# A change to a kernel

A Trainium2 kernel in Tile. Each change is traced through the code before it is run; then its result is given, and at the end why.

## The inputs

From the reference program:

~~~python
D_MODEL = 1024
BATCH = 1
SEQ = 1024
DEPTH = 1
CHUNK = 64
D_MIX = D_MODEL
HEAD_DIM = 64
N_HEADS_A = 8
N_HEADS_B = 8
D_A = N_HEADS_A * HEAD_DIM
D_B = N_HEADS_B * HEAD_DIM
SG_BLOCK = 128
Q_BLOCK = 128
D_FF = 2816
CONV_W = 3
EPS = 1e-6
D_IN = 2 * D_A + 3 * D_B + N_HEADS_B
DEPTH_2 = 2
GRID_W = 64
CTX_LEN = 256
A_HEADS = D_MODEL // (2 * HEAD_DIM)
A_WIDTH = A_HEADS * 2 * HEAD_DIM
A_IN_WIDTH = 4 * A_WIDTH
B_HEADS = D_MODEL // HEAD_DIM
B_KV_HEADS = 4
B_GROUP = B_HEADS // B_KV_HEADS
B_WIDTH = B_HEADS * HEAD_DIM
B_KV_WIDTH = B_KV_HEADS * HEAD_DIM
B_IN_WIDTH = 2 * B_WIDTH + 2 * B_KV_WIDTH
MIX_WIDTH = A_WIDTH
WINDOW = 128
BAND = Q_BLOCK + 2 * WINDOW
ROPE_THETA = 10000.0
NORM_EPS = 1e-6
SUBLN_EPS = 1e-5
NEG_INF = -1e30
ATTN_SCALE = HEAD_DIM ** -0.5
N_A_LAYERS = (DEPTH_2 + 1) // 2
N_B_LAYERS = DEPTH_2 // 2
_drawn_inputs = setup_inputs
def setup_inputs(seed=0):
    out = dict(first_inputs(seed))
    for name, value in second_inputs(seed + 1).items():
        if name != "x":
            out[name + "_2"] = value
    return out
def setup_inputs(seed=0):
    import zlib
    import numpy as np
    out = dict(_drawn_inputs(seed))
    spreads = {}
    factors = {'norm_mix_g': 3.295,
     'sg_ln_g': 7.86,
     'norm_ffn_g': 4.504,
     'b_conv': 4.303,
     'norm_final_g': 2.705,
     'b_mod_2': 4.468,
     'norm_g_2': 5.507,
     'a_lambda_q1_2': 7.545,
     'a_lambda_k1_2': 8.0,
     'a_subln_g_2': 7.719,
     'b_sink_2': 8.0,
     'final_g_2': 2.742}
    for name, (base, spread) in spreads.items():
        noise = np.random.default_rng([zlib.crc32(name.encode()), seed]).standard_normal(out[name].shape)
        drawn = base * np.exp(spread * noise) if base else spread * noise
        out[name] = __import__('jax').numpy.asarray(drawn.astype(out[name].dtype))
    for name, factor in factors.items():
        out[name] = (out[name] * factor).astype(out[name].dtype)
    return out
~~~

## The kernel

This version passes the check below. Parts that the changes do not touch are left out, as marked.

~~~python
from contextlib import ExitStack
import numpy as np
import concourse.bass as bass
import concourse.tile as tile
from concourse import mybir
F32 = mybir.dt.float32
F32R = mybir.dt.float32r
AF = mybir.ActivationFunctionType
ALU = mybir.AluOpType
AX = mybir.AxisListType
PSUM = bass.MemoryType.PSUM
DRAM = bass.MemoryType.DRAM
P = 128
T = 1024
D = 1024
KC = D // P
NB = T // P
CTX = 256
TT = CTX + T
FF_PAIRS = 22
FF_GROUPS = (3, 3, 3, 3, 3, 3, 4)
NEG = -1e30
BIG_NEG = -3.0e38
EARLY = 0
NF = 4
# ... lines 26 to 35 stand in the diff
LAM_INIT = 0.2
def body(tc, a, stop=None):
    nc = tc.nc
    top = ExitStack()
    with top:
        cp = top.enter_context(tc.tile_pool(name="const", bufs=1))
        ps = top.enter_context(tc.tile_pool(name="ps", bufs=1, space=PSUM))
        dr = top.enter_context(tc.tile_pool(name="dr", bufs=1, space=DRAM))
        prog = Prog(tc, nc, a, cp, ps, dr, stop)
        prog.run()
        prog.xpool.close()
# ... lines 47 to 55 stand in the diff
    def order(self, names):
        return self.tc.manual_schedule(engines={getattr(mybir.EngineType, n) for n in names.split()}) if names else ExitStack()
    def pool(self, name, bufs=1, side=None):
        return self.tc.tile_pool(name=name, bufs=bufs, side=side, reuse_waits="tile")
    def big(self):
        return self.ps.tile([P, 1024], F32, tag="big", name="big", bufs=2)
    def sm(self):
        return self.ps.tile([P, 512], F32, tag="sm", name="sm", bufs=3)
    def acc(self):
        return self.ps.tile([P, 512], F32, tag="acc", name="accp", bufs=1)
    def open_w(self):
        self.wstack = ExitStack()
        self.wpool = self.wstack.enter_context(self.pool("W"))
    def const(self, key, shape, dtype=F32, eng=None):
        t = self.cp.tile(list(shape), dtype, name="c_" + key)
        (eng or self.nc.sync).dma_start(t, self.a[key])
        return t
    def lo(self, eng, out, src, hi):
        eng.tensor_tensor(out, src, hi.bitcast(F32), ALU.subtract)
    def setup(self):
        nc = self.nc
        self.cols = {}
        self.cols["g_mix"] = self.const("g_mix", (P, KC), eng=nc.sync)
        self.ones = self.cp.tile([P, P], F32, name="ones")
        nc.vector.memset(self.ones, 1.0)
        self.mhalf = self.cp.tile([P, 16], F32, name="mhalf")
        nc.vector.memset(self.mhalf, -0.5)
    def setup2(self):
        nc = self.nc
        self.ident = self.const("ident", (P, P))
        for key in ("g_ffn", "g_fin1", "g_n0", "g_n1", "g_fin2"):
            self.cols[key] = self.const(key, (P, KC))
        self.mods = []
        for l in range(2):
            self.mods.append(self.cp.tile([P, 24, 2], F32, name=f"mod{l}"))
        self.bmod = [self.const(f"b_mod{l}", (P, 24)) for l in range(2)]
        self.cvec = self.cp.tile([P, 2, KC], F32, name="cvec")
        nc.sync.dma_start(self.cvec, self.a["cvec"])
        nc.scalar.activation(self.cvec, self.cvec, AF.Silu)
    def weights(self, src, shape, tag="w", raw_bufs=2, bufs=2, pool=None, parts=None):
        nc = self.nc
        pool = pool or self.wpool
        raw = pool.tile(shape, F32, tag=tag + "r", name="wr", bufs=raw_bufs)
        nc.sync.dma_start(raw, src)
        (p0, t0, b0), (p1, t1, b1) = parts or ((pool, tag + "h", bufs), (pool, tag + "l", bufs))
        hi = p0.tile(shape, F32R, tag=t0, name="wh", bufs=b0)
        lo = p1.tile(shape, F32R, tag=t1, name="wl", bufs=b1)
        nc.scalar.copy(hi, raw)
        self.lo(nc.gpsimd, lo, raw, hi)
        return hi, lo
    def tok_banks(self, ts, width, odd=0):
        if odd:
            return ts, [(self.sm() if i < 3 else self.acc())[:, 0:width] for i in range(len(ts))]
        bg = [self.big() for _ in range((len(ts) + 1) // 2)]
# ... lines 110 to 119 left out
    def gemm_tok(self, lhs, src, groups, width, evac, first=None):
        for i, ts in enumerate(groups):
            if i or first is None:
                bank = self.tok_banks(ts, width, i % 2)
                for kk in range(KC // 2):
                    self.tok_step(bank, self.weights(src(kk), [P, 2, width]), lhs, kk)
            else:
                bank = first
            for t, o in zip(*bank):
                evac(t, o)
    def split_t(self, pool, mode, tp, hi, lo, w):
        nc = self.nc
        if mode == 0:
            nc.scalar.copy(hi, tp)
# ... lines 134 to 139 left out
        nc.scalar.copy(tv, tp)
        if mode == 3:
            z = self.zero[:, 0:w]
# ... lines 143 to 145 left out
        else:
            nc.scalar.copy(hi, tv)
        self.lo(nc.gpsimd, lo, tv, hi)
    def sumsq(self, pool, acc, chunk, k, w, scale=None, tag="sq"):
        nc = self.nc
        if k == 0:
            self.nc.scalar.activation(acc, chunk, AF.Square, **({} if scale is None else {"scale": scale}))
            return
        sq = pool.tile([P, w], F32, tag=tag, name="sq", bufs=2)
        nc.scalar.activation(sq, chunk, AF.Square, **({} if scale is None else {"scale": scale}))
        nc.vector.tensor_tensor(acc, acc, sq, ALU.add)
# ... lines 157 to 167 left out
    def rows(self, pool, r, n):
# ... lines 169 to 173 left out
        t = pool.tile([2 * n, P], F32R, tag="rows", name="rows", bufs=1)
        self.nc.vector.tensor_copy(t, tp[0:2 * n, 0:P])
        return t
    def spread(self, out, t, erow, b0, b1):
        for b in range(b0, b1):
            self.nc.tensor.matmul(out[:, (b - b0) * P:(b - b0 + 1) * P], erow[:, b, :], t, start=True, stop=True)
    def bcast(self, pool, out, r, n):
        for b0 in range(0, n, 4):
            w = min(4, n - b0)
            rr = pool.tile([P, 4, P], F32, tag="rr", name="rr", bufs=1)
            self.nc.vector.tensor_copy(rr[:, 0:w], r[:, b0:b0 + w].unsqueeze(2).broadcast_to([P, w, P]))
# ... lines 185 to 187 left out
            self.nc.scalar.copy(out[:, b0 * P:(b0 + w) * P], o[:, 0:w * P])
    def dump(self, key):
        if self.stop == key:
# ... lines 191 to 211 left out
    def mix(self):
# ... lines 213 to 220 left out
        with ExitStack() as st:
            fa, first, mask, ca = self.mix_in(st, qd, kd, vd, cd)
# ... lines 223 to 225 left out
            def part(n, h, box={}):
                if h == 0:
                    box["w"] = self.weights(a["w_out"][n][:, 0:4, :], [P, 4, P])
                wh, wl = box["w"]
                o = self.sm()
                sl = slice(h * 512, (h + 1) * 512)
                for i in range(4):
                    for j, (w, m) in enumerate(((wh, ca[i][0]), (wh, ca[i][1]), (wl, ca[i][0]))):
                        nc.tensor.matmul(o, w[:, i, :], m[:, sl], start=(i == 0 and j == 0), stop=(i == 3 and j == 2))
                nc.vector.tensor_tensor(self.X[n][:, sl], o, self.X[n][:, sl], ALU.add)
            def split_ob(c):
                hi, lo = [self.cat.tile([P, T], F32R, tag=f"ca{e}", name=f"cb{e}", bufs=4) for e in range(2)]
                nc.scalar.copy(hi, ob[c])
                self.lo((nc.gpsimd, nc.vector)[c % 2], lo, ob[c], hi)
                cb.append((hi, lo))
            fill = [lambda n=n, h=h: part(n, h) for n in range(KC) for h in range(2)]
            with self.order(FOX_ORDER):
                self.fox(fa, first, mask, ob, fill, split_ob, qd, kd, vd, cd)
            split_ob(3)
            for n in range(0, KC, 2):
                w = [self.weights(a["w_out"][n + x][:, 4:8, :], [P, 4, P]) for x in range(2)]
                o = [self.big() for _ in range(2)]
# ... lines 248 to 250 left out
    def gemm2(self, os, ws, mh, ml, cut=None):
# ... lines 252 to 254 left out
        for i0, i1 in ((0, cut), (cut, n)):
            for o, (wh, wl) in zip(os, ws):
                for i in range(i0, i1):
                    for j, (w, m) in enumerate(((wh, mh[i]), (wh, ml[i]), (wl, mh[i]))):
# ... lines 259 to 261 left out
    def mix_in(self, st, qd, kd, vd, cd):
        nc, a = self.nc, self.a
        X = self.X
        with ExitStack() as sh:
# ... lines 266 to 275 left out
            with self.pool("sqp") as sq:
                acc = sq.tile([P, T], F32, name="acc")
                wf = sq.tile([P, KC, P], F32R, name="wf")
# ... lines 279 to 289 left out
                for kk in range(KC // 2):
# ... lines 291 to 295 left out
                    if kk == 0:
                        wfr = sq.tile([P, KC, 8], F32, name="wfr")
# ... lines 298 to 301 left out
                    for k in (2 * kk, 2 * kk + 1):
                        self.sumsq(sq, acc, X[k], k, T)
# ... lines 304 to 306 left out
                fo = [self.sm() for _ in range(2)]
                for k in range(KC):
                    for j, m in enumerate((hh[k], hl[k])):
# ... lines 310 to 313 left out
                self.bcast(sq, rb, rt, NB)
# ... lines 315 to 321 left out
            sg = ExitStack()
            gp = sg.enter_context(self.pool("sgu"))
# ... lines 324 to 336 left out
            nc.scalar.copy(sgh, sgr)
            self.lo(nc.gpsimd, sgl, sgr, sgh)
            vcs = {}
            def put_v(t, o):
# ... lines 341 to 350 left out
                nc.scalar.activation(vt, vc, AF.Square)
                nc.vector.reduce_sum(st_v[:, t, :], v3, axis=AX.X)
            def ln_v(t0):
# ... lines 354 to 357 left out
                for t in range(t0, t0 + 4):
# ... lines 359 to 362 left out
                    nc.scalar.copy(vnh[:, t - t0, :], vc)
# ... lines 364 to 373 left out
            def put_vb(t, o):
                if t == 0:
                    ln_v(4)
                    sg.close()
# ... lines 378 to 381 left out
                nc.scalar.copy(vhl[:, :, 0:64], v3)
# ... lines 383 to 387 left out
            ca = [[cat.tile([P, T], F32R, tag=f"ca{e}", name=f"ca{e}", bufs=4) for e in range(2)] for _ in range(4)]
            for c in range(4):
                for b0 in (0, 4):
                    tp = self.sm()
                    for b in range(4):
                        nc.tensor.transpose(tp[:, b * P:(b + 1) * P], u[:, b0 + b, c * P:(c + 1) * P], self.ident)
                    sl = slice(b0 * P, b0 * P + 512)
                    self.split_t(None, 0, tp, ca[c][0][:, sl], ca[c][1][:, sl], 512)
# ... lines 396 to 400 left out
            with self.pool("qk") as fp:
                for n in (0, 4, 1, 5, 2, 6, 3, 7):
# ... lines 403 to 409 left out
                    nc.scalar.copy(zh, z)
# ... lines 411 to 415 left out
                    if n == 1:
                        first = self.fox_load(fa, 0, mask, qd, kd, vd, cd)
        return fa, first, mask, ca
    def forget(self, fp, o, rb, cd):
# ... lines 420 to 423 left out
        for h in (0, 1):
            sl = slice(h * 512, (h + 1) * 512)
            nc.scalar.copy(z[:, sl], o[h][32:40, :])
            nc.vector.tensor_tensor(z[:, sl], o[h][0:8, :], z[:, sl], ALU.add)
# ... lines 428 to 445 left out
    def fox(self, fa, first, mask, obs, fill, split_ob, qd, kd, vd, cd):
        nc = self.nc
        with ExitStack() as st:
            fb = st.enter_context(self.pool("fstk1"))
            ap = st.enter_context(self.pool("fatt", bufs=2))
            heads, state = [first], {"tr": [], "av": [], "next": [], "fill": fill, "n": 0}
            for h in range(8):
                if h:
                    heads.append(self.fox_load((fa, fb)[h % 2], h, mask, qd, kd, vd, cd))
# ... lines 455 to 473 left out
    def fox_head(self, ap, head, state, obs, split_ob):
# ... lines 475 to 477 left out
        for i2 in range(NB // 2):
            nj = 2 * i2 + 2
            def av(pt, nj=nj, i2=i2):
                box = {}
                def one(j):
                    if j == 0:
                        box["o"] = self.acc()
                    o = box["o"]
                    x = P if j == nj - 1 else 0
                    for e in range(2):
                        nc.tensor.matmul(o[:, x:256], v[:, j, :], pt[j // 4][e][:, j % 4, x:256],
                                         start=(j == 0 and e == 0), stop=(j == nj - 1 and e == 1))
                def put():
                    o = box["o"]
                    t = ap.tile([64, 256], F32, tag="ot", name="ot")
                    nc.scalar.copy(t, o[64:128, 0:256])
                    r0 = 64 * (h % 2)
                    nc.vector.tensor_tensor(ob[r0:r0 + 64, i2 * 256:(i2 + 1) * 256], o[0:64, 0:256], t, ALU.add)
                return [lambda j=j: one(j) for j in range(nj)] + [put]
# ... lines 497 to 499 left out
            for b in range(2):
                i = 2 * i2 + b
                p, steps = self.fox_rows(ap, i, q1, k1, k2, bias, bd)
                if b == 0:
                    pt = [[ap.tile([P, 4, 2 * P], F32R, tag=f"pt{e}", name=f"pt{e}", bufs=3) for e in range(2)]
                          for _ in range((nj + 3) // 4)]
                self.fox_slot(ap, state, steps)
                state["tr"] = [lambda j0=j0, p=p, i=i, b=b, pt=pt: self.fox_tr(ap, p, i, b, pt, j0) for j0 in range(0, i + 1, 4)]
                if b == 1:
                    state["next"] = av(pt)
    def fox_slot(self, ap, state, steps):
        last = not steps
        av = state["av"]
        state["av"] = []
        state["n"] += 1
        fill = []
        if state["fill"] and (state["n"] % 3 == 2 or state["n"] < 5 or last):
            fill = [state["fill"].pop(0)] if not last else state["fill"]
        weave(steps, state["tr"], av, fill)
        state["tr"] = []
        if state["next"]:
            state["av"], state["next"] = state["next"], []
        if last:
            weave(state["av"])
    def fox_tr(self, ap, p, i, b, pt, j0):
        w = min(4, i + 1 - j0)
        tp = self.sm()
        for j in range(w):
            self.nc.tensor.transpose(tp[:, j * P:(j + 1) * P], p[:, (j0 + j) * P:(j0 + j + 1) * P], self.ident)
        t3 = tp[:, 0:w * P].rearrange("p (j q) -> p j q", j=w)
        dst = (slice(None), slice(0, w), slice(b * P, (b + 1) * P))
        self.split_t(ap, 0, t3, pt[j0 // 4][0][dst], pt[j0 // 4][1][dst], w * P)
    def fox_rows(self, ap, i, q1, k1, k2, bias, bd):
# ... lines 533 to 544 left out
        def qk(c0, c1):
            for km, kk in enumerate((k1, k2)):
# ... lines 547 to 560 left out
        steps = [lambda c=c: qk(*c) for c in parts]
        last = steps[-1]
        steps[-1] = lambda: (last(), soft())
        return p, steps
    def ffn(self):
# ... lines 566 to 571 left out
        with ExitStack() as st:
            g = self.cols["g_ffn"]
            with self.pool("sq2") as sq:
                acc = sq.tile([P, T], F32, name="acc2")
                for k in range(KC):
# ... lines 577 to 579 left out
                    self.sumsq(sq, acc, self.X[k], k, T)
                rt = sq.tile([P, NB], F32, name="rt_ffn")
                self.rsqrt_tok(rt, self.tok_sum(acc, NB), D, 1e-6)
                self.bcast(sq, rb, rt, NB)
# ... lines 584 to 587 left out
            steps = self.mod_steps(0, yp)
# ... lines 589 to 599 left out
            def pair(i):
# ... lines 601 to 606 left out
                nc.scalar.copy(gh, cv)
# ... lines 608 to 617 left out
            for gsize in FF_GROUPS:
                gs = []
                for i in range(gsize):
                    gs.append(pair(c0 + i))
                    for _ in range(2 if 2 <= c0 + i < 5 else 1):
                        next(steps, None)
# ... lines 624 to 628 left out
    def ffn_last(self, yp, c0, gs):
# ... lines 630 to 638 left out
        self.r1 = [rt[:, h, 0:4] for h in range(2)]
# ... lines 640 to 642 left out
        for n in range(KC):
# ... lines 644 to 646 left out
            nc.scalar.copy(w[0], raw)
            self.lo(nc.gpsimd, w[1], raw, w[0])
            ws.append(w)
# ... lines 650 to 663 left out
        for h in range(2):
            sl = slice(h * 512, (h + 1) * 512)
            banks = []
            for n in range(KC):
                if n % 4 == 0:
                    big = [self.big() for _ in range(2)]
                    banks = [big[x // 2][:, 512 * (x % 2):512 * (x % 2) + 512] for x in range(4)]
                    for i0, i1 in ((0, n_ - 1), (n_ - 1, n_)):
                        for x in range(4):
                            wh, wl = ws[n + x]
                            for i in range(i0, i1):
                                for j, (w, m) in enumerate(((wh, gs[i][0]), (wh, gs[i][1]), (wl, gs[i][0]))):
                                    nc.tensor.matmul(banks[x], w[:, i, :], m[:, sl], start=(i == 0 and j == 0),
                                                     stop=(i == n_ - 1 and j == 2))
                o = banks[n % 4]
                x = self.X[n][:, sl]
                nc.vector.tensor_tensor(x, o, x, ALU.add)
                for v in range(2):
                    acc = accs[v][:, sl]
                    f = {"scale": gf[:, n:n + 1]} if v else {}
                    if n == 0:
                        nc.scalar.activation(acc, x, AF.Square, **f)
                    else:
                        sq = yp.tile([P, 512], F32, tag="y", name="sq", bufs=2)
                        nc.scalar.activation(sq, x, AF.Square, **f)
                        (nc.vector, nc.gpsimd)[v].tensor_tensor(acc, acc, sq, ALU.add)
                if h == 1 and n == 1:
                    stats(0)
                    steps = self.conv_steps(yp, "y", 0, 0, rb2, gx)
                if h == 1 and n >= 2:
                    next(steps, None)
        for _ in steps:
            pass
        stats(1)
        for _ in self.conv_steps(yp, "y", 0, 1, rb2, gx):
# ... lines 699 to 705 left out
    def conv_steps(self, pool, tag, l, h, rb, gx):
        nc = self.nc
        sl = slice(h * 512, (h + 1) * 512)
        late = None
        for k in range(KC):
            b = self.mods[l][:, k, 0:1]
            hi, lo = self.A[0][k][:, sl], self.A[1][k][:, sl]
            t = pool.tile([P, 512], F32, tag=tag, name="ht", bufs=2)
            nc.vector.scalar_tensor_tensor(t, self.X[k][:, sl], gx[:, k:k + 1], rb[:, sl], op0=ALU.mult, op1=ALU.mult)
# ... lines 715 to 721 left out
    def ctx_norm(self, pool, l, ct):
        nc = self.nc
        acc = pool.tile([P, CTX], F32, name="accc")
        for k in range(KC):
            if k == 0:
                nc.scalar.activation(acc, ct[k], AF.Square)
            else:
                t = pool.tile([P, CTX], F32, tag="sqc", name="sqc", bufs=2)
                nc.scalar.activation(t, ct[k], AF.Square)
# ... lines 731 to 742 left out
    def mod_steps(self, l, pool):
        nc = self.nc
        for third in range(3):
            acc = [pool.tile([P, D], F32, tag=f"macc{v}", name=f"macc{v}", bufs=1) for v in range(2)]
            for k in range(KC):
# ... lines 748 to 755 left out
                if k == KC - 1:
# ... lines 757 to 761 left out
                    sl = slice(third * KC, (third + 1) * KC)
                    nc.vector.tensor_tensor(self.mods[l][:, sl, :], o[:, 0:16].rearrange("p (n v) -> p n v", v=2),
                                            self.bmod[l][:, sl].unsqueeze(2).broadcast_to([P, KC, 2]), ALU.add)
# ... lines 765 to 769 left out
    def tt_half(self, o, w, A, k, h):
        for j, (e, x) in enumerate(((0, 0), (0, 1), (1, 0))):
            self.nc.tensor.matmul(o[:, h * 512:h * 512 + 512], w[e][:, k, :], A[x][k][:, h * 512:h * 512 + 512],
                                  start=(k == 0 and j == 0), stop=(k == KC - 1 and j == 2))
    def tt_ctx(self, c, w, C, k):
        for j, (e, x) in enumerate(((0, 0), (0, 1), (1, 0))):
            self.nc.tensor.matmul(c[:, 0:CTX], w[e][:, k, :], C[x][k],
                                  start=(k == 0 and j == 0), stop=(k == KC - 1 and j == 2))
    def gemm_tt(self, w, A, C):
# ... lines 779 to 781 left out
        for k in range(KC):
            for j, (e, x) in enumerate(((0, 0), (0, 1), (1, 0))):
# ... lines 784 to 789 left out
    def rope_pair(self, pool, wsrc, dst, ctx, cs, sn):
# ... lines 791 to 794 left out
        for x in range(2):
            zh.append(pool.tile([P, off + T], F32R, tag="zh", name="zh", bufs=2))
            zl.append(pool.tile([P, off + T], F32R, tag="zl", name="zl", bufs=2))
# ... lines 798 to 802 left out
            m.append((mc, ms))
            if ctx:
                nc.scalar.copy(zh[x][:, 0:CTX], c[:, 0:CTX])
                self.lo(nc.vector, zl[x][:, 0:CTX], c[:, 0:CTX], zh[x][:, 0:CTX])
        for x in range(2):
            z, t = (m[0][0], m[1][1]) if x == 0 else (m[1][0], m[0][1])
            nc.gpsimd.tensor_tensor(z, z, t, ALU.subtract if x == 0 else ALU.add)
            nc.scalar.copy(zh[x][:, off:], z)
            self.lo(nc.vector, zl[x][:, off:], z, zh[x][:, off:])
            nc.sync.dma_start(dst(0, x), zh[x].bitcast(F32))
            nc.sync.dma_start(dst(1, x), zl[x].bitcast(F32))
    def ctx_tiles(self, pool):
        self.C = [[pool.tile([P, CTX], F32R, name=f"c{x}{k}") for k in range(KC)] for x in "hl"]
    def put_xprime(self):
        nc = self.nc
        rb = self.hpool.tile([P, T], F32, tag="rb", name="rb1")
        for h in range(2):
            self.bcast(self.hpool, rb[:, 512 * h:512 * h + 512], self.r1[h], 4)
# ... lines 821 to 824 left out
    def layer0(self):
        nc, a = self.nc, self.a
        self.xd = self.dr.tile([KC, P, T], F32, name="xd")
        q2 = self.dr.tile([16, 2, 2, 32, TT], F32, name="q2")
        k2 = self.dr.tile([16, 2, 2, 32, TT], F32, name="k2")
        v2 = self.dr.tile([8, P, 20 - NF, P], F32, name="v2")
        g2 = self.dr.tile([8, P, TT], F32, name="g2")
        o2 = self.dr.tile([8, P, TT], F32, name="o2")
        lam = self.cp.tile([P, 1], F32, name="lam")
        src = q2, k2, v2
        rs = ExitStack()
        with ExitStack() as sc:
            hp = sc.enter_context(self.pool("ctxh"))
            self.ctx_tiles(hp)
            with self.pool("wva") as wp:
# ... lines 840 to 842 left out
                for blk in range(2):
                    def put(t, o):
                        if blk == 0 and t == 6:
                            self.ctx_norm(wp, 0, ct)
                        dst = lambda i: v2[4 * blk:4 * blk + 4, :, i, :].rearrange("h p e -> p h e")
                        v3 = lambda x: x.rearrange("p (h e) -> p h e", h=4)
                        if t < NF:
                            v = wp.tile([P, 512], F32, tag="v", name="v", bufs=2)
                            nc.scalar.copy(v, o)
                            nc.sync.dma_start(dst(t), v3(v))
# ... lines 853 to 855 left out
                        nc.scalar.copy(vh, o)
                        self.lo(nc.vector, vl, o, vh)
                        nc.sync.dma_start(dst(t), v3(vh.bitcast(F32)))
                        nc.sync.dma_start(dst(t + 10 - NF), v3(vl.bitcast(F32)))
# ... lines 860 to 862 left out
            with ExitStack() as st:
                zp = st.enter_context(self.pool("za"))
                steps = self.mod_steps(1, zp)
# ... lines 866 to 876 left out
                nc.vector.scalar_tensor_tensor(lam, l2[:, 1:2], -LAM_INIT, l2[:, 0:1], op0=ALU.add, op1=ALU.subtract)
                for j in range(4):
                    for d, base in ((q2, 0), (k2, 8)):
                        self.rope_pair(zp, [a["w_aqk"][base + 2 * j + x] for x in range(2)],
                                       lambda hlx, x, d=d, j=j: d[4 * j:4 * j + 4, hlx, x], True, cs, sn)
                        for _ in range(3):
                            next(steps, None)
            sa = rs.enter_context(self.pool("stk0", side="right"))
            first = self.diff_load(sa, 0, src)
            with self.pool("zg") as zp:
                for h in range(8):
                    o, c = self.gemm_tt(self.weights(a["w_ag"][h], [P, KC, P]), self.A, self.C)
                    g = zp.tile([P, TT], F32, tag="g", name="g", bufs=2)
                    nc.scalar.activation(g[:, CTX:], o, AF.Silu)
                    nc.scalar.activation(g[:, 0:CTX], c[:, 0:CTX], AF.Silu)
                    nc.sync.dma_start(g2[h], g)
# ... lines 893 to 895 left out
        sb = self.spool = self.sstack.enter_context(self.pool("stk1"))
        dst = ExitStack()
        ap = dst.enter_context(self.pool("datt", bufs=2))
        with self.order(DIFF_ORDER):
            self.diff(sa, sb, ap, first, src, o2, g2, lam)
        self.open_w()
        self.alloc_x(True)
        with ExitStack() as st:
            oh, ol = [], []
            oc = st.enter_context(self.pool("oc"))
            for k in range(KC):
                pool, tag, n = (sa, "stk", 6) if k < 3 else (ap, "p0", NP0) if k < 5 else (ap, "p1", NP1) if k < 6 else (oc, "p", 4)
                oh.append(pool.tile([P, TT], F32R, tag=tag, name="oh", bufs=n))
                ol.append(pool.tile([P, TT], F32R, tag=tag, name="ol", bufs=n))
                x = ap.tile([P, TT], F32, tag=("O", "g", "dg")[k % 3], name="ox", bufs=(2, 1, 1)[k % 3])
                nc.sync.dma_start(x, o2[k])
                nc.scalar.copy(oh[k], x)
                self.lo((nc.vector, nc.gpsimd)[k % 2], ol[k], x, oh[k])
            gate = self.mods[0]
            A, C = [[[x[:, c0:c1] for x in y] for y in (oh, ol)] for c0, c1 in ((CTX, TT), (0, CTX))]
            for n in range(KC):
                o, c = self.gemm_tt(self.weights(a["w_o"][0, n], [P, KC, P]), A, C)
                nc.vector.scalar_tensor_tensor(self.X[n], o, gate[:, 16 + n, 0:1], self.X[n], op0=ALU.mult, op1=ALU.add)
                nc.vector.scalar_tensor_tensor(self.CT[n], c[:, 0:CTX], gate[:, 16 + n, 1:2], self.CT[n], op0=ALU.mult, op1=ALU.add)
        self.wstack.close()
        dst.close()
        rs.close()
        self.open_w()
    def alloc_x(self, load):
        xc = [self.spool.tile([P, TT], F32, tag="stk" if k < 6 else f"Y{k}", name=f"Y{k}", bufs=6 if k < 6 else 1)
              for k in range(KC)]
        self.X, self.CT = [x[:, CTX:] for x in xc], [x[:, 0:CTX] for x in xc]
        for k in range(KC):
            self.nc.sync.dma_start(self.X[k], self.xd[k])
            self.nc.sync.dma_start(self.CT[k], self.a["ctxT"][:, k, :])
    def diff_load(self, sp, h, src):
        nc = self.nc
        q2, k2, v2 = src
        t = lambda n: sp.tile([P, TT], F32R, tag="stk", name=n, bufs=6)
        maps = []
        for m in range(2):
            hm = 2 * h + m
            q, ka, kb = t("q"), t("ka"), t("kb")
            nc.sync.dma_start(q.bitcast(F32), q2[hm].rearrange("a x d t -> (a x d) t"))
            for r0 in (0, 64):
                nc.sync.dma_start(ka[r0:r0 + 64, :].bitcast(F32), k2[hm, 0].rearrange("x d t -> (x d) t"))
                nc.sync.dma_start(kb[r0:r0 + 64, :].bitcast(F32), k2[hm, 1].rearrange("x d t -> (x d) t"))
            maps.append((q, ka, kb))
        v = sp.tile([P, NF, P], F32, tag="v", name="v", bufs=1)
        nc.sync.dma_start(v, v2[h, :, 0:NF])
        vr = sp.tile([P, 20 - 2 * NF, P], F32R, tag="vr", name="vr", bufs=1)
        nc.sync.dma_start(vr.bitcast(F32), v2[h, :, NF:])
        return maps, (v, vr)
    def diff(self, sa, sb, ap, first, src, o2, g2, lam):
        nc = self.nc
        with ExitStack() as st:
            bp = st.enter_context(self.pool("dtmp"))
            zero = self.zero = bp.tile([P, 640], F32, name="zero")
            nc.gpsimd.memset(zero, 0.0)
            sg = ap.tile([P, 1], F32, name="sg", bufs=1)
            nc.gpsimd.dma_start(sg, self.a["subg"])
# ... lines 957 to 993 stand in the diff
            self.nc.tensor.transpose(tp[:, j * P:(j + 1) * P], p[:, (j0 + j) * P:(j0 + j + 1) * P], self.ident)
        t3 = tp[:, 0:w * P].rearrange("p (j q) -> p j q", j=w)
        dst = (slice(None), slice(0, w), slice(b * P, (b + 1) * P))
        if QUADS[j0 // 4] is None:
# ... lines 998 to 1010 stand in the diff
                nc.tensor.matmul(o, v[0][:, j, :], x[0], **f)
            else:
                vh, vl = v[1][:, j - NF, :], v[1][:, j + 10 - 2 * NF, :]
                nc.tensor.matmul(o, vh, x[0], start=(j == 0), stop=False)
# ... lines 1015 to 1022 stand in the diff
        def square():
# ... lines 1024 to 1030 stand in the diff
            nc.vector.tensor_tensor(r1, r1, r1, ALU.mult)
            nc.vector.tensor_scalar(r1, r1, 1e-5, None, op0=ALU.mult)
            nc.vector.scalar_tensor_tensor(r, ms, 1.0 / P, r1, op0=ALU.mult, op1=ALU.add)
            self.rsqrt(r)
        def rows():
            box["t"] = self.rows(ap, box["r"], 10)
        def scale(b0, b1):
# ... lines 1038 to 1054 stand in the diff
            c0, c1 = parts[e]
            s = self.big()
            w = c1 - c0
            if w <= 512:
                off, cuts = 0, ((c0, c1),)
            else:
                off, cuts = 512 - w // 2, ((c0, c0 + w // 2), (c0 + w // 2, c1))
            for km, kk in enumerate((ka, kb)):
                for x0, x1 in cuts:
                    nc.tensor.matmul(s[:, off + x0 - c0:off + x1 - c0], q[:, i * P:(i + 1) * P], kk[:, x0:x1],
                                     start=(km == 0), stop=(km == 1))
            mx = mxs[m]
            nc.vector.tensor_tensor_reduce(ps[m][:, c0:c1], s[:, off:off + w], zero[:, 0:w], op0=ALU.add, op1=ALU.max,
                                           scale=1.0, scalar=BIG_NEG, accum_out=mx[:, e:e + 1])
            if e == len(parts) - 1:
                nb = ap.tile([P, 1], F32, tag="nb", name="nb", bufs=6)
                if e:
                    nc.vector.tensor_scalar(nb, mx[:, 0:1], mx[:, 1:2], -0.125, op0=ALU.max, op1=ALU.mult)
                else:
                    nc.vector.tensor_scalar(nb, mx[:, 0:1], -0.125, None, op0=ALU.mult)
                nc.scalar.activation(ps[m][:, 0:n], ps[m][:, 0:n], AF.Exp, bias=nb, scale=0.125,
                                     accum_out=r1[:, i:i + 1] if m == 0 else r2)
                if m == 1:
                    nc.vector.reciprocal(r2, r2)
                    nc.vector.tensor_scalar(r2, r2, r1[:, i:i + 1], lam, op0=ALU.mult, op1=ALU.mult)
                    nc.vector.scalar_tensor_tensor(ps[0][:, 0:n], ps[1][:, 0:n], r2, ps[0][:, 0:n],
                                                   op0=ALU.mult, op1=ALU.add)
        def early(m, e):
            if EARLY:
                with self.tc.high_priority(EARLY):
                    qk(m, e)
            else:
                qk(m, e)
        return ps[0], [lambda m=m, e=e: early(m, e) for m in range(2) for e in range(len(parts))]
    def layer1(self):
        nc, a = self.nc, self.a
        q3 = self.dr.tile([16, 2, 2, 32, T], F32, name="q3")
        k3 = self.dr.tile([4, 2, 2, 32, TT], F32, name="k3")
        v3 = self.dr.tile([4, P, 10, P], F32, name="v3")
        g3 = self.dr.tile([8, P, T], F32, name="g3")
        with ExitStack() as sh:
            hp = self.hpool = sh.enter_context(self.pool("H1"))
            self.A = self.h_tiles(hp)
            self.ctx_tiles(hp)
            with self.pool("mdn") as sq:
                acc = sq.tile([P, T], F32, name="acc1")
                for k in range(KC):
                    self.sumsq(sq, acc, self.X[k], k, T)
                r = sq.tile([P, NB], F32, name="r1")
                self.rsqrt_tok(r, self.tok_sum(acc, NB), D, 1e-6)
                rb = sq.tile([P, T], F32, name="rb")
                self.gs = sq.tile([P, 2, KC], F32, name="gs1")
                self.scales(1, "g_n1")
                self.bcast(sq, rb, r, NB)
                for h in range(2):
                    for _ in self.conv_steps(sq, "ht", 1, h, rb, self.gs[:, 0, :]):
                        pass
                self.ctx_norm(sq, 1, self.CT)
            with ExitStack() as st:
# ... lines 1114 to 1118 left out
                def put(t, o):
                    vhl = zp.tile([P, 4, P], F32R, tag="vhl", name="vhl", bufs=2)
                    o3 = o.rearrange("p (h e) -> p h e", h=4)
                    nc.scalar.copy(vhl[:, :, 0:64], o3)
# ... lines 1123 to 1129 left out
            with self.pool("zg") as zp:
                for h in range(8):
                    o, _ = self.gemm_tt(self.weights(a["w_bg"][h], [P, KC, P]), self.A, None)
# ... lines 1133 to 1137 left out
        O = op.enter_context(self.pool("O1"))
        OT = O.tile([P, KC, T], F32, name="OT")
        O = [OT[:, h, :] for h in range(8)]
# ... lines 1141 to 1143 left out
        with ExitStack() as st:
# ... lines 1145 to 1147 left out
            for k in range(KC):
                nc.scalar.copy(oh[k], O[k])
                self.lo((nc.vector, nc.gpsimd)[k % 2], ol[k], O[k], oh[k])
# ... lines 1151 to 1159 left out
    def window(self, O, q3, k3, v3, g3):
        nc = self.nc
        with ExitStack() as st:
# ... lines 1163 to 1173 left out
            for kv in range(4):
                ka = sp.tile([P, TT], F32R, tag="ka", name="ka", bufs=2)
                kb = sp.tile([P, TT], F32R, tag="kb", name="kb", bufs=2)
# ... lines 1177 to 1182 left out
                for g in range(4):
                    q = sp.tile([P, T], F32R, tag="q", name="q", bufs=5)
                    nc.sync.dma_start(q.bitcast(F32), q3[4 * kv + g].rearrange("a x d t -> (a x d) t"))
                    qs.append(q)
                for i in range(NB):
                    pl, jb, steps = self.win_rows(ap, i, kv, qs, ka, kb, wm, wm0, sink, nsink)
                    weave(steps, pend.pop(0) if len(pend) == 2 else [])
                    pend.append(self.win_out(ap, i, kv, pl, jb, v, O, g3))
            for x in pend:
                weave(x)
    def win_rows(self, ap, i, kv, qs, ka, kb, wm, wm0, sink, nsink):
        nc = self.nc
        hs = slice(4 * kv, 4 * kv + 4)
        b0, b1 = max(0, i - 1), min(NB, i + 2)
        jb = [0, 1] + [2 + b for b in range(b0, b1)]
# ... lines 1198 to 1203 left out
        pl = [ap.tile([P, 640], F32, tag="p", name="p", bufs=12) for _ in range(4)]
        def qk(g):
            s = self.big()
            for km, kk in enumerate((ka, kb)):
# ... lines 1208 to 1210 left out
                nc.tensor.matmul(s[:, 512:256 + n], ql, kk[:, CTX + b0 * P:CTX + b1 * P], **f)
# ... lines 1212 to 1226 left out
    def win_out(self, ap, i, kv, pl, jb, v, O, g3):
        nc = self.nc
        box = {}
        def tr(j):
# ... lines 1231 to 1236 left out
            box[j] = hi, lo
        def av(j):
            if j == 0:
                box["o"] = self.acc()
            o = box["o"]
            nc.tensor.matmul(o, v[:, jb[j], :], box[j][0], start=(j == 0), stop=False)
            nc.tensor.matmul(o, v[:, jb[j], :], box[j][1], start=False, stop=(j == len(jb) - 1))
        def put():
            o = box["o"]
            tmp = ap.tile([64, 512], F32, tag="ot", name="ot")
            nc.scalar.copy(tmp, o[64:128, :])
            o4 = o.rearrange("p (c g q) -> p c g q", c=2, g=2)
            t4 = tmp.rearrange("p (c g q) -> p c g q", c=2, g=2)
            for g in range(2):
                nc.vector.tensor_tensor(O[64 * g:64 * g + 64, 2 * kv:2 * kv + 2, i * P:(i + 1) * P],
                                        o4[0:64, :, g, :], t4[:, :, g, :], ALU.add)
            if i == NB - 1:
                for c in range(2):
                    gt = ap.tile([P, T], F32, tag="g", name="g", bufs=1)
                    nc.sync.dma_start(gt, g3[2 * kv + c])
                    nc.gpsimd.tensor_tensor(O[:, 2 * kv + c, :], O[:, 2 * kv + c, :], gt, ALU.mult)
        nj = len(jb)
        steps = []
        for j in range(nj + 1):
            if j < nj:
                steps.append(lambda j=j: tr(j))
            if j:
                steps.append(lambda j=j: av(j - 1))
        steps.append(put)
        return steps
    def final(self):
        nc = self.nc
        with self.pool("fin") as sq:
            acc = sq.tile([P, T], F32, name="accf")
            for k in range(KC):
                self.sumsq(sq, acc, self.X[k], k, T)
            rt = sq.tile([P, NB], F32, name="rtf")
            self.rsqrt_tok(rt, self.tok_sum(acc, NB), D, 1e-6)
            rb = sq.tile([P, T], F32, name="rbf")
            self.bcast(sq, rb, rt, NB)
# ... lines 1277 to 1297 left out
def layout(x, norm_mix_g, w_in, f_bias, sg_ln_g, sg_w, sg_b, w_out, norm_ffn_g, w_up, w_conv, b_conv,
# ... lines 1299 to 1301 left out
    A = {}
# ... lines 1303 to 1359 left out
~~~

## The check

Each version is built for the chip and then run in the instruction-level simulator with its race detector on. The run must end, and the outputs must be finite and agree with the reference within bounds. A version can fail by a data race, a semaphore race, a deadlock, NaN or inf, wrong values, a read of memory that it has not written, or a refusal by the build. The simulator fills memory that was never written with NaN and refuses most reads of bytes that still belong to an earlier tile. Tile gives a tile its slot at its first write; tiles of one tag take their slots in the order in which the code first writes them, while other ready work may be reordered; a deadlock over slots is found when the kernel is built.

## Change 1, to the kernel above

~~~diff
--- before.py
+++ after.py
@@ -26,10 +26,11 @@
 QUADS = (None, 2, 2)
 NP0, NP1 = 4, 2
 DELAY = 2
+XROW = 2
 DIFF_ORDER = "PE"
 WIN_ORDER = ""
 FOX_ORDER = ""
-TAIL = 4
+TAIL = 3
 TOK8 = ((0, 1, 2, 3), (4, 5, 6, 7))
 TOK10 = ((2, 3, 4, 5), (6, 7, 8, 9), (0, 1))
 WIN_MODES = (0, 0, 0, 0, 0)
@@ -47,9 +48,15 @@
         prog.wstack.close()
         prog.sstack.close()
 def weave(*lists):
-    steps = sorted(((i + 0.5) / len(l), j, i) for j, l in enumerate(lists) for i in range(len(l)))
-    for _, j, i in steps:
-        lists[j][i]()
+    steps = []
+    for j, l in enumerate(lists):
+        l = [x if isinstance(x, tuple) else (1, x) for x in l]
+        total, at = sum(w for w, _ in l), 0
+        for i, (w, f) in enumerate(l):
+            steps.append(((at + 0.5 * w) / total, j, i, f))
+            at += w
+    for x in sorted(steps, key=lambda x: x[:3]):
+        x[3]()
 class Prog:
     def __init__(self, tc, nc, a, cp, ps, dr, stop):
         self.tc, self.nc, self.a, self.cp, self.ps, self.dr, self.stop = tc, nc, a, cp, ps, dr, stop
@@ -957,37 +964,61 @@
             nc.vector.tensor_scalar(sg, sg, 1.0 - LAM_INIT, None, op0=ALU.mult)
             erow = ap.tile([20, 10, P], F32R, name="erow", bufs=1)
             nc.vector.tensor_tensor(erow, *(self.ident[0:20, x:x + 10].unsqueeze(2).broadcast_to([20, 10, P]) for x in (0, 10)), ALU.add)
-            tail, trs, av = [], [], []
-            def slot(steps, n=99):
-                nonlocal av
-                tr, nxt, b = trs.pop(0) if len(trs) == DELAY or not steps else ([], [], 0)
-                take = (len(av) + 1) // 2 if b == 0 and steps else len(av)
-                weave(steps, tr, av[:take], [tail.pop(0)] if tail and n >= TAIL else [])
-                av = av[take:] + nxt
+            slots = [[] for _ in range(80)]
+            loads = {0: first}
+            def load(h):
+                loads[h] = self.diff_load((sa, sb)[h % 2], h, src)
+            def put_row(s, h, i, pair, nj, O, r1):
+                def start():
+                    maps, v = loads[h]
+                    p, steps = self.diff_rows(ap, i, nj * P, maps, zero, lam, r1)
+                    return steps, p, v
+                def emit():
+                    steps, p, v = start()
+                    trs = [(min(4, nj - j0), lambda j0=j0: self.diff_tr(bp, p, nj, i % 2, pair, j0)) for j0 in range(0, nj, 4)]
+                    slots[s + DELAY].append(trs)
+                    if i % 2:
+                        av = self.diff_av(nj, v, pair, O, i // 2)
+                        n = (len(av) + 1) // 2 if nj > 2 else len(av)
+                        slots[s + DELAY + 1].append(av[:n])
+                        slots[s + DELAY + 2].append(av[n:])
+                    return steps
+                return emit
+            rows = [[] for _ in range(80)]
             for h in range(8):
-                maps, v = self.diff_load((sa, sb)[h % 2], h, src) if h else first
                 r1 = ap.tile([P, 10], F32, tag="r1", name="r1")
-                O = ap.tile([P, TT], F32, tag="O", name="O")
-                for qg in range(5):
-                    nj = 2 if qg == 0 else 10
-                    at = []
-                    for c, j0 in enumerate(range(0, nj, 4)):
-                        w = min(4, 10 - j0)
-                        if QUADS[c] is None:
-                            at.append([bp.tile([P, w, 2 * P], F32, tag=f"a{c}", name="at", bufs=2)])
-                        else:
-                            at.append([bp.tile([P, w, 2 * P], F32R, tag=f"a{c}{e}", name="at", bufs=2) for e in range(2)])
-                    for b in range(2):
-                        p, steps = self.diff_rows(ap, 2 * qg + b, nj * P, maps, zero, lam, r1)
-                        slot(steps, 2 * qg + b)
-                        tr = [lambda j0=j0, p=p, nj=nj, b=b, at=at: self.diff_tr(bp, p, nj, b, at, j0) for j0 in range(0, nj, 4)]
-                        trs.append((tr, self.diff_av(nj, v, at, O, qg) if b else [], b))
-                tail = self.diff_tail(ap, O, r1, sg, erow, g2[h], o2[h])
-            while trs:
-                slot([], 0)
-            weave(av)
-            weave(tail)
-    def diff_tr(self, ap, p, nj, b, at, j0):
+                O = lambda box={}: box.setdefault(0, None) or box.update({0: ap.tile([P, TT], F32, tag="O", name="O")}) or box[0]
+                s0 = 8 * h
+                pair = {}
+                for b in range(2):
+                    rows[s0 + XROW + b].append(put_row(s0 + XROW + b, h, b, pair, 2, O, r1))
+                for i in range(2, 10):
+                    if i % 2 == 0:
+                        pair = {}
+                    rows[s0 + i - 2].append(put_row(s0 + i - 2, h, i, pair, 10, O, r1))
+                for x, step in enumerate(self.diff_tail(ap, O, r1, sg, erow, g2[h], o2[h])):
+                    slots[s0 + 10 + DELAY + x].append([step])
+                for s in range(s0, s0 + 8):
+                    if s == s0 + 5 and h < 7:
+                        load(h + 1)
+                    weave(*[emit() for emit in rows[s]], *slots[s])
+            for s in range(64, 80):
+                weave(*slots[s])
+    def diff_at(self, bp, nj):
+        if nj == 2:
+            return [[bp.tile([P, 2, 2 * P], F32, tag="ax", name="ax", bufs=1)]]
+        at = []
+        for c, j0 in enumerate(range(0, nj, 4)):
+            w = min(4, 10 - j0)
+            if QUADS[c] is None:
+                at.append([bp.tile([P, w, 2 * P], F32, tag=f"a{c}", name="at", bufs=2)])
+            else:
+                at.append([bp.tile([P, w, 2 * P], F32R, tag=f"a{c}{e}", name="at", bufs=2) for e in range(2)])
+        return at
+    def diff_tr(self, ap, p, nj, b, pair, j0):
+        if b == 0 and j0 == 0:
+            pair["at"] = self.diff_at(ap, nj)
+        at = pair["at"]
         w = min(4, nj - j0)
         tp = self.sm()
         for j in range(w):
@@ -998,13 +1029,13 @@
             self.nc.scalar.copy(at[j0 // 4][0][dst], t3)
         else:
             self.split_t(ap, QUADS[j0 // 4], t3, at[j0 // 4][0][dst], at[j0 // 4][1][dst], w * P)
-    def diff_av(self, nj, v, at, O, qg):
+    def diff_av(self, nj, v, pair, O, qg):
         nc = self.nc
         box = {}
         def one(j):
             if j == 0:
                 box["o"] = self.acc()
-            o = box["o"][:, 0:256]
+            o, at = box["o"][:, 0:256], pair["at"]
             f = dict(start=(j == 0), stop=(j == nj - 1))
             x = [y[:, j % 4, :] for y in at[j // 4]]
             if j < NF:
@@ -1015,8 +1046,8 @@
                 nc.tensor.matmul(o, vh, x[1], start=False, stop=False)
                 nc.tensor.matmul(o, vl, x[0], start=False, stop=(j == nj - 1))
             if j == nj - 1:
-                nc.scalar.copy(O[:, qg * 256:(qg + 1) * 256], o)
-        return [lambda j=j: one(j) for j in range(nj)]
+                nc.scalar.copy(O()[:, qg * 256:(qg + 1) * 256], o)
+        return [(4 if j < NF else 3, lambda j=j: one(j)) for j in range(nj)]
     def diff_tail(self, ap, O, r1, sg, erow, gsrc, dst):
         nc = self.nc
         box = {}
@@ -1024,7 +1055,7 @@
             box["g"] = ap.tile([P, TT], F32, tag="g", name="g", bufs=1)
             nc.sync.dma_start(box["g"], gsrc)
             box["sq"] = ap.tile([P, TT], F32, tag="dg", name="dsq", bufs=1)
-            nc.scalar.activation(box["sq"], O, AF.Square)
+            nc.scalar.activation(box["sq"], O(), AF.Square)
         def stats():
             ms = self.tok_sum(box["sq"], 10)
             r = box["r"] = ap.tile([P, 10], F32, tag="sr", name="sr")
@@ -1038,17 +1069,20 @@
             o = self.sm()
             sl = slice(b0 * P, b1 * P)
             self.spread(o, box["t"], erow, b0, b1)
-            nc.vector.scalar_tensor_tensor(O[:, sl], O[:, sl], sg, o[:, 0:(b1 - b0) * P], op0=ALU.mult, op1=ALU.mult)
+            nc.vector.scalar_tensor_tensor(O()[:, sl], O()[:, sl], sg, o[:, 0:(b1 - b0) * P], op0=ALU.mult, op1=ALU.mult)
         def gate():
             scale(6, 10)
-            nc.gpsimd.tensor_tensor(O, O, box["g"], ALU.mult)
-            nc.sync.dma_start(dst, O)
+            nc.gpsimd.tensor_tensor(O(), O(), box["g"], ALU.mult)
+            nc.sync.dma_start(dst, O())
         return [square, stats, rows, lambda: scale(0, 2), lambda: scale(2, 6), gate]
     def diff_rows(self, ap, i, n, maps, zero, lam, r1):
         nc = self.nc
         r2 = ap.tile([P, 1], F32, tag="r", name="r", bufs=4)
         parts = ((0, 256),) if n == 256 else ((0, 640), (640, 1280))
-        ps = [ap.tile([P, TT], F32, tag=f"p{m}", name="p", bufs=(NP0, NP1)[m]) for m in range(2)]
+        if n == 256:
+            ps = [ap.tile([P, n], F32, tag=f"px{m}", name="px", bufs=(2, 1)[m]) for m in range(2)]
+        else:
+            ps = [ap.tile([P, TT], F32, tag=f"p{m}", name="p", bufs=(NP0, NP1)[m]) for m in range(2)]
         mxs = [ap.tile([P, 2], F32, tag="mx", name="mx", bufs=6) for _ in range(2)]
         def qk(m, e):
             q, ka, kb = maps[m]
~~~

### Trace

1. The diff in order.
 - Constants: `XROW = 2` is new. `TAIL` goes from 4 to 3; its only printed use, in `slot`, is removed.
 - `weave` now takes weighted `(w, f)` entries.
 - `diff`: the `slot` queue is replaced by 80 `slots` and 80 `rows`. Context rows i=0,1 move to s0+2 and s0+3, beside main rows. Loads are issued at s0+5. `O` becomes a lazy lambda.
 - `diff_at`: new tag `ax` (bufs=1, [128,2,256] F32). The tiles are created in `diff_tr`.
 - `diff_av`: takes `pair` and `O()`, with weights 4 or 3. It uses PSUM tag `acc`.
 - `diff_tail`: calls `O()`.
 - `diff_rows`: new tags `px0` (bufs=2) and `px1` (bufs=1) for n=256.

2. `weave`. Bare functions become `(1, x)`. For an empty list the inner loop has no trips, so `total` 0 is never a divisor. The sort uses `x[:3]`, so functions are never compared. The `diff_tr` entries and the `diff_av` entries are two-tuples and unpack; the tail's `[step]` is a bare function. This closes.

3. Index range. The last head has s0=56. Its last row is at 63, its transposes at 65, its AV at 66 and 67, and its tail at 56+10+2+x, so 68 to 73. All are below 80, and `for s in range(64, 80)` drains them.

4. `O`. Each head evaluates the lambda anew, so each gets its own `box`. The first call creates the tile; later calls return it. Head 0's first call is the copy ending i=2,3. Row 3 runs at s=1, so its AV halves are at 4 and 5. Row 9 runs at s=7, with halves at 10 and 11. `square` runs at 12, after every column group. `gate` is at 17. Head 1's O is first written at 13 and head 2's at 21, so the pool's two buffers cover it. This closes.

5. Loads. Is a K or V tile overwritten while its head still needs it? `load(h + 1)` at s0+5 takes the pool of head h-1. That head's last row was at s0-1 and its last AV at s0+2 and s0+3. Every use is issued before the new load's writes, and Tile orders those writes behind the uses. `loads[h+1]` is filled before slot s0+8 reads it.

6. `r1` and the tail's tags. Row 2 of head h writes r1 first at s0; `stats` reads at s0+13; head h+2 writes at s0+16. Tags `g` and `dg` have bufs=1: the next head's `square` is at s0+20, after `gate` at s0+17. This closes.

7. Row tiles. Context rows use `px0`, written at s0+2 and s0+3 and transposed at s0+4 and s0+5. Two buffers hold both, and the next head comes eight slots later. `px1` is finished within its own row. `ax` is made at b=0, j0=0 and both halves are written at s0+4 and s0+5, before `one` reads `pair["at"]` at s0+6. `put_row` receives `pair` as an argument, so rebinding `pair` in the loop does no harm.

8. PSUM `acc`. The tag is declared as `self.ps.tile([P, 512], F32, tag="acc", name="accp", bufs=1)`. `one(0)` takes the tile, later `one(j)` add into it, and the last copies it out. Can two such groups be open together? Before, `av = av[take:] + nxt` put the next group behind the unfinished one in one list. Now each odd row appends to `slots[s + DELAY + 1]` and `slots[s + DELAY + 2]` on its own.

9. Slot by hand, head 0, s=3. `rows[3]` holds context row 1 (appended first) and main row 5.
 - Context row 1, nj=2: `n = len(av)` = 2, so both entries go to `slots[6]`; `slots[7]` gets an empty list.
 - Main row 5, nj=10: n = 5, so j=0..4 go to `slots[6]` and j=5..9 to `slots[7]`.
 So `slots[6]` holds both AV lists as separate arguments of `weave`.

10. Positions in slot 6.
 - Context weights are 4 and 4, total 8: positions 0.25 and 0.75.
 - Main weights are 4,4,4,4,3, total 19: 2/19=0.105, 6/19=0.316, 10/19=0.526, 14/19=0.737, 17.5/19=0.921.
 Order of issue: main `one(0)` takes acc tile A and writes it. Context `one(0)` takes acc tile B. Main `one(1)` writes A, and so on. Main j=5..9 and the copy out of A come only in slot 7.

11. Does a second slot exist for B? No: bufs=1. B's first matmul needs A released, and A's release depends on all its accessors, the last being the matmuls and the `nc.scalar.copy` of slot 7.

12. Might the scheduler move B's matmul behind A's group? The whole call runs in `with self.order(DIFF_ORDER)`, with `DIFF_ORDER = "PE"`, and `order` returns `manual_schedule` for that engine. That reads as keeping TensorE's instructions in written order. Then B's matmul stands before A's `one(1)` in the PE stream and waits for A's release, which needs matmuls behind it. The Trainium skill also says that matmuls start and complete in program order, so nothing behind it can free A. The cycle is closed, and recurs in every head.

13. Remaining PSUM tags. `big` in `qk` and `sm` in `diff_tr` are taken, filled and evacuated within one step, so mixing rows in a slot leaves no group open there. The new SBUF tags add 2 KiB (`ax`) and 3 KiB (`px0`, `px1`) per partition; the total cannot be formed from the printed lines. The operands' engines are as before.

14. Weighing. Loads, O, r1, row tiles and indices hold. The single `acc` slot is claimed at slot 6 by the context group between the first and second matmul of an open main group, under fixed PE order. That is certain from the code's order, provided the manual schedule keeps written order, and would be found when the slots are assigned at build. A space refusal is only a possibility. The forecast is a deadlock over the `acc` slot.

Verdict before the run: it deadlocks (chance of passing: 4 in 100).

### Result

The version deadlocked.

~~~text
DeadlockException: Deadlock detected!
Tile v_13615 (needed by I-13616, InstDMACopy from kernel.py::952) is waiting for a slot of tag 'v' (without tag= or offset=, a tile's tag is its name) of pool 'stk0' (bufs=1); all of that tag's slots are held by v_11895.
Tile vr_13617 (needed by I-13618, InstDMACopy from kernel.py::954) is waiting for a slot of tag 'vr' (without tag= or offset=, a tile's tag is its name) of pool 'stk0' (bufs=1); all of that tag's slots are held by vr_11897.
Tile q_13599 (needed by I-13602, InstDMACopy from kernel.py::946) is waiting for a slot of tag 'stk' of pool 'stk0' (bufs=6); all of that tag's slots are held by ka_11880, ka_11888, kb_11881, kb_11889, q_11879, q_11887.
Tile g_14271 (needed by I-14272, InstDMACopy from kernel.py::1056) is waiting for a slot of tag 'g' (without tag= or offset=, a tile's tag is its name) of pool 'datt' (bufs=1); all of that tag's slots are held by g_13551.
Tile q_14319 (needed by I-14322, InstDMACopy from kernel.py::946) is waiting for a slot of tag 'stk' of pool 'stk1' (bufs=6); all of that tag's slots are held by ka_12921, ka_12929, kb_12922, kb_12930, q_12920, q_12928.
Tile v_14335 (needed by I-14336, InstDMACopy from kernel.py::952) is waiting for a slot of tag 'v' (without tag= or offset=, a tile's tag is its name) of pool 'stk1' (bufs=1); all of that tag's slots are held by v_12936.
Tile vr_14337 (needed by I-14338, InstDMACopy from kernel.py::954) is waiting for a slot of tag 'vr' (without tag= or offset=, a tile's tag is its name) of pool 'stk1' (bufs=1); all of that tag's slots are held by vr_12938.
Tile accp_13045 (needed by I-13046, InstMatmult from kernel.py::1042) is waiting for a slot of tag 'acc' of pool 'ps' (bufs=1); all of that tag's slots are held by accp_13026.
If the tiles on a line above must be live at the same time, raise bufs= for their tag or give some of them another tag.
  line 1389, in kernel: with tile.TileContext(nc, schedule_with_timeline_sim=True) as tc:
~~~

## Trying a fix

Steps 9 to 12 of the trace found it: accp_13045, needed by matmul I-13046, is the context group's tile, and accp_13026 the open main group's, under `acc` with bufs=1. The cure is one serial AV list per slot, context group first.

~~~diff
--- before.py
+++ after.py
@@ -965,5 +965,5 @@
             erow = ap.tile([20, 10, P], F32R, name="erow", bufs=1)
             nc.vector.tensor_tensor(erow, *(self.ident[0:20, x:x + 10].unsqueeze(2).broadcast_to([20, 10, P]) for x in (0, 10)), ALU.add)
-            slots = [[] for _ in range(80)]
+            slots = [[[]] for _ in range(80)]
             loads = {0: first}
             def load(h):
@@ -981,6 +981,6 @@
                         av = self.diff_av(nj, v, pair, O, i // 2)
                         n = (len(av) + 1) // 2 if nj > 2 else len(av)
-                        slots[s + DELAY + 1].append(av[:n])
-                        slots[s + DELAY + 2].append(av[n:])
+                        slots[s + DELAY + 1][0] += av[:n]
+                        slots[s + DELAY + 2][0] += av[n:]
                     return steps
                 return emit
~~~

Slot s0+6 now issues both context AV steps and their copy, then main j=0..4; slot s0+7 closes the main group. The other main groups keep their own pairs of slots, so no two `acc` groups overlap. Operands are transposed by s0+5, and the lists stay weighted. The remaining risk is the unseen SBUF total with `ax`, `px0` and `px1`, or another fault the deadlock hid; both seem less likely than a pass. Chance of passing: 85 in 100.

The patched version passed the check.

The run confirms that the written order now builds and gives right values, with `ax`, `px0` and `px1` fitting; it was not run on a chip. The patch removes the deadlock. It gives up only the interleaving of the context AV steps with the main ones in slot s0+6; both stay woven among the rows and transposes. Raising `bufs` of `acc`, as the message suggests, has no room: `big` takes four of the eight PSUM banks, `sm` three and `acc` one.

## Why change 1 failed

The deciding rule is Tile's: under one slot of a tag, a second group may take its tile only after the first group's last use has been issued. In this code `acc` has one slot, and `DIFF_ORDER = "PE"` keeps TensorE in the written order. The earlier kernel was protected by `av = av[take:] + nxt`, one list in group order. The waits on `stk`, `v`, `vr` and `g` are likely consequences of the one on `acc`.

On a chip. The build stops while the instructions are being ordered, so no program exists and nothing reaches a chip.

The trace in hindsight. The forecast was right. Steps 8 to 12 decided it, and they hold: the single `acc` slot, the two AV lists in one slot, the positions and the fixed PE order.

Step 12 rested on a reading of `manual_schedule`, whose body is not printed; the reported wait of I-13046 fits that reading but does not name the order. Step 13 left the space total open; the patched version keeps `ax`, `px0` and `px1`, so they fit. Its pass also bears out steps 3 to 7 on loads, `O`, `r1` and row tiles, which the patch leaves alone.

To carry over. When a rescheduling change splits work into independent lists that are interleaved, lay out one slot's issue order and check for each tag that no group takes a tile while `bufs` earlier tiles of that tag still have uses to be issued, above all where an engine's order is fixed. With `bufs=1` that means one group at a time.
